# A change to a kernel

A Trainium2 kernel in raw Bass. Each change is traced through the code before it is run; then its result is given, and at the end why.

## The inputs

From the reference program:

~~~python
D_MODEL = 2048
BATCH = 1
SEQ = 256
DEPTH = 1
DEC_BATCH = 8
DEC_SEQ = 1
PAST_LEN = 2048
PAGE_SIZE = 128
CONV_W = 4
SSD_HEAD_DIM = 64
SSD_INNER = D_MODEL // 2
SSD_HEADS = SSD_INNER // SSD_HEAD_DIM
SSD_GROUPS = 2
SSD_HPG = SSD_HEADS // SSD_GROUPS
SSD_STATE = 128
SSD_CHUNK = 128
SSD_CONV_DIM = SSD_INNER + 2 * SSD_GROUPS * SSD_STATE
GDN_DK = 128
GDN_DV = 128
GDN_VDIM = D_MODEL // 2
GDN_HEADS = GDN_VDIM // GDN_DV
GDN_CHUNK = 64
GDN_CONV_DIM = GDN_HEADS * (2 * GDN_DK + GDN_DV)
D_MIX = SSD_INNER + GDN_VDIM
IN_SPLITS = (SSD_INNER, SSD_CONV_DIM, SSD_HEADS, GDN_CONV_DIM, GDN_HEADS, GDN_HEADS, GDN_VDIM)
IN_DIM = SSD_INNER + SSD_CONV_DIM + SSD_HEADS + GDN_CONV_DIM + 2 * GDN_HEADS + GDN_VDIM
PEER_HEADS = 8
PEER_NKEYS = 128
PEER_EXPERTS = PEER_NKEYS * PEER_NKEYS
PEER_DKEY = 256
PEER_TOPK = 16
PEER_BLOCK = 128
EPS = 1e-6
kernel_name = "hymba_ssd_gdn_peer_adaln_step"
~~~

The reference program's inputs, by name, type and shape:

~~~text
x_prompt: float32 [1, 256, 2048]
x_sample: float32 [8, 1, 2048]
c_prompt: float32 [1, 2048]
c_sample: float32 [8, 2048]
state_ssd: float32 [1, 8, 16, 64, 128]
state_ssd_conv: float32 [1, 8, 3, 1536]
state_gdn: float32 [1, 8, 8, 128, 128]
state_gdn_conv: float32 [1, 8, 3, 3072]
w_ada: float32 [1, 2048, 12288]
b_ada: float32 [1, 12288]
norm1_w: float32 [1, 2048]
norm2_w: float32 [1, 2048]
w_in: float32 [1, 2048, 6688]
ssd_conv_w: float32 [1, 4, 1536]
ssd_conv_b: float32 [1, 1536]
ssd_dt_bias: float32 [1, 16]
ssd_A_log: float32 [1, 16]
ssd_D: float32 [1, 16]
ssd_norm_w: float32 [1, 1024]
gdn_conv_w: float32 [1, 4, 3072]
gdn_dt_bias: float32 [1, 8]
gdn_A_log: float32 [1, 8]
gdn_norm_w: float32 [1, 128]
w_out: float32 [1, 2048, 2048]
peer_w_q: float32 [1, 2048, 2048]
peer_sub_keys: float32 [1, 8, 2, 128, 128]
peer_u: float32 [1, 16384, 2048]
peer_v: float32 [1, 16384, 2048]
final_norm_w: float32 [2048]
~~~

## The kernel

This version passes the check below. Parts that the changes do not touch are left out, as marked.

~~~python
from contextlib import ExitStack
import concourse.bass as bass
from concourse import mybir
ALU = mybir.AluOpType
ACT = mybir.ActivationFunctionType
F32 = mybir.dt.float32
F32R = mybir.dt.float32r
BF16 = mybir.dt.bfloat16
U32 = mybir.dt.uint32
SB = 56280
AX = mybir.AxisListType.X
P = 128
D = 2048
KT = D // P
TP, TS = 256, 8
T = TP + TS
NC = 9
CH = 128
HS, HG = 16, 8
CT = 36
TQ, TK, TV, TX, TB, TC = 0, 8, 16, 24, 32, 34
RAW = 3 + TP + 4 * TS
CV = RAW - 3
EPS = 1e-6
LV = 7
TOPK = 16
TILES = ((TP, TS), (0, P), (P, P))
GT = 11
NG = T // GT
EARLY = 10
QE = 32
GDN_STEPS = 12
SLOTS = 4
N_ADA1, N_CONV, N_GATE, N_ADA2, N_OUT, N_Q, N_U = 32, CT, 16, 64, 16, 16, 128
T_CONV = N_ADA1
T_GATE = T_CONV + N_CONV
T_ADA2 = T_GATE + N_GATE
T_OUT = T_ADA2 + N_ADA2
T_REST = T_ADA2 + 48
T_Q = T_OUT + N_OUT
T_U = T_Q + N_Q
L_OUT = N_CONV + N_GATE
L_Q = L_OUT + N_OUT
L_E = L_Q + N_Q
class Steps:
    def __init__(self, eng, sem):
        self.eng, self.sem, self.base, self.k = eng, sem, 0, 0
    def mark(self, ins):
        ins.then_inc(self.sem, 1)
        self.k += 1
    def settle(self):
        self.eng.wait_ge(self.sem, self.base + self.k)
    def link(self, ins):
        self.mark(ins)
        self.settle()
    def enter(self, i, per):
        self.out, self.per, self.k = self.base + self.k, per, 0
        self.base = i * per + self.out
    def leave(self, count):
        assert self.k == self.per, (self.k, self.per)
        self.base, self.k = self.out + count * self.per, 0
def build(nc, a, o):
    with ExitStack() as ctx:
        sem_of = {}
        def sem(name):
            if name not in sem_of:
                sem_of[name] = ctx.enter_context(nc.semaphore(name))
            return sem_of[name]
        ps = ctx.enter_context(nc.psum_tensor("ps", [P, 8, 512], F32))
# ... lines 70 to 86 left out
        def take(*dims, parts=P):
            n = 1
            for d in dims:
                n *= d
            off = left[0]
            left[0] += n + (n % 2)
            return view(off, *dims, parts=parts)
        def take_r(*dims):
            off = left[0]
            n = 1
            for d in dims:
                n *= d
            left[0] += n
            v = view(off, *dims, of=F32R)
            return v, v.bitcast(F32)
        def take_b(*dims):
            n = 1
            for d in dims:
                n *= d
            off = left[0]
            left[0] += (n + 3) // 4 * 2
            return view(off, *dims, of=BF16)
        wring = take(SLOTS, KT, P)
        hT = take(KT, T)
        mod = take(96, NC)
# ... lines 112 to 114 left out
        ident, ones, tri = cst[:, 0:128], cst[:, 128:256], cst[:, 256:384]
        iota = cst[:, 384:512]
        lvl = cst[:, 512:512 + LV * 128].rearrange("p (l i) -> p l i", l=LV)
        epsc = cst[:, 512 + LV * 128:512 + LV * 128 + 2]
# ... lines 119 to 122 left out
        def pview(n):
            v = par[:, po[0]:po[0] + n]
            po[0] += n
            return v
        n1w, n2w, fnw, bada = pview(16), pview(16), pview(16), pview(96)
# ... lines 128 to 131 left out
        sqb = take(4, T)
        nrm = take(2, T)
        xT_off = left[0]
        xT = take(KT, T)
        base = left[0]
        TKB = (6, 0, 4)
# ... lines 138 to 142 left out
        BR = take(32, TP)
# ... lines 144 to 170 left out
        hTl = view(hT_off, KT, T, of=F32R)
        mixl = view(left[0], KT, T, of=F32R)
        tail_off = left[0]
        SR = view(left[0], 32, 3, TS)
        adasb = view(left[0] + 768, 512)
        h1h, h1h_f = take_r(KT, T)
# ... lines 177 to 197 left out
        BC = take(2, 4 * 128)
# ... lines 199 to 213 left out
        G = take(2 * QE, T)
# ... lines 215 to 219 left out
        acc = take(KT, T)
        hTh, hTh_f = take_r(KT, T)
# ... lines 222 to 254 left out
        def _(sp):
            landed = [sem(f"w_landed{s}") for s in range(SLOTS)]
            gemm_done = sem("gemm_done")
            sp.dma_start(cT, a["condT"]).then_inc(sem("ld_cond"), 16)
            lo_ready = sem("lo_ready")
            def tiles(src, free, n0, count, t0=0, first=0):
                with sp.Fori(first, count // SLOTS) as i:
                    for s in range(SLOTS):
                        sp.wait_ge(free, i * SLOTS + (n0 + s - SLOTS + 1))
                        sp.dma_start(wring[:, s, :, :], src[i * SLOTS + (t0 + s)]).then_inc(landed[s], 16)
            def four(src, free, n0, t0=0):
                for s in range(SLOTS):
                    sp.wait_ge(free, n0 + s - SLOTS + 1)
                    sp.dma_start(wring[:, s, :, :], src[t0 + s]).then_inc(landed[s], 16)
            for s in range(SLOTS):
                sp.dma_start(wring[:, s, :, :], a["w_ada"][s]).then_inc(landed[s], 16)
                if s == 0:
                    sp.dma_start(cst, a["consts"]).then_inc(sem("ld_const"), 16)
                    sp.dma_start(par, a["params"]).then_inc(sem("ld_par"), 16)
                if s == 1:
                    sp.dma_start(xT, a["xT"]).then_inc(sem("ld_x"), 16)
                if s == 2:
                    sp.dma_start(wsm, a["w_small"]).then_inc(sem("ld_wsm"), 16)
                    sp.dma_start(csi, a["conv_state"]).then_inc(sem("ld_csi"), 16)
            tiles(a["w_ada"], gemm_done, 0, N_ADA1, first=1)
            four(a["w_in"], gemm_done, T_CONV)
            tiles(a["w_in"], lo_ready, 0, N_CONV + N_GATE, first=1)
            four(a["w_ada"], lo_ready, L_OUT, t0=N_ADA1)
            tiles(a["w_ada"], gemm_done, T_ADA2, N_ADA2, t0=N_ADA1, first=1)
            four(a["w_out"], gemm_done, T_OUT)
            tiles(a["w_out"], lo_ready, L_OUT, N_OUT, first=1)
            tiles(a["w_q"], lo_ready, L_Q, N_Q)
            with sp.Fori(0, N_U // SLOTS) as i:
                for half, src in enumerate((a["peer_u"], a["peer_v"])):
                    for s in range(SLOTS):
                        sp.wait_ge(lo_ready, i * (2 * SLOTS) + (L_E + SLOTS * half + s - SLOTS + 1))
                        sp.dma_start(wring[:, s, :, :], src[i * SLOTS + s]).then_inc(landed[s], 16)
            sp.wait_ge(sem("coef_ready"), N_U + 2)
            sp.wait_ge(sem("x1_stored"), 16)
            sp.dma_start(xT, a["x1_dram"]).then_inc(sem("x1_back"), 16)
            sp.wait_ge(sem("y_ready"), 1)
            sp.dma_start(o["yT"], hT).then_inc(sem("y_stored"), 16)
            sp.wait_ge(sem("y_stored"), 16)
        @block.tensor
        def _(pe):
            landed = [sem(f"w_landed{s}") for s in range(SLOTS)]
            gemm_done = sem("gemm_done")
            sq_n = [0]
            norms = [0]
            def mm(out, l, r, start=True, stop=True):
                return pe.matmul(out, l, r, start=start, stop=stop)
            def tr(out, in_):
                return pe.transpose(out, in_, ident[0:in_.shape[0], 0:in_.shape[0]])
            def tile(out, b, n, high, low):
                pe.wait_ge(sem("hi_ready"), n + 1)
                for k in range(KT):
                    mm(out, whi[:, b, k, :], high[:, k, :], k == 0, False)
                    mm(out, whi[:, b, k, :], low[:, k, :], False, False)
                pe.wait_ge(sem("lo_ready"), n + 1)
                for k in range(KT):
                    last = mm(out, wlo[:, b, k, :], high[:, k, :], False, k == KT - 1)
                last.then_inc(gemm_done, 1)
            def norm(count):
                k = norms[0]
                norms[0] += 1
                if k >= 2:
                    pe.wait_ge(sem("norm_sqrt"), k - 1)
                for j in range(count):
                    n = sq_n[0]
                    sq_n[0] += 1
                    pe.wait_ge(sem("sq_ready"), n + 1)
                    mm(ps[:, 4 + k % 2, 0:T], ones, sqb[:, n % 4, :], j == 0, j == count - 1
                       ).then_inc(sem("sq_used"), 1)
            pe.sem_inc(sem("v_done"), 1)
            pe.sem_inc(sem("g_ps"), 2)
            pe.wait_ge(sem("cond_ready"), 1)
            pe.wait_ge(sem("ld_const"), 16)
            def ada_part(s):
                for j in range(4):
                    last = pe.matmul(ps[32 * j:32 * j + 32, 6, :], sT[:, 4 * s + j, :],
                                     wring[:, s, :, :].rearrange("p (k c) n -> p k (c n)", k=4)[:, j, :],
                                     start=s == 0, stop=s == SLOTS - 1, tile_position=(0, 32 * j))
                last.then_inc(gemm_done, 1)
            def ada_turn(n, col):
                pe.wait_ge(sem("ada_sb"), n)
                for j in range(4):
                    last = mm(ps[:, 7, bass.ds(col + j * NC, NC)], adasb[:, j * P:(j + 1) * P], sel)
                last.then_inc(sem("ada_ps"), 1)
            with pe.Fori(0, N_ADA1 // SLOTS) as i:
                for s in range(SLOTS):
                    pe.wait_ge(landed[s], i * 16 + 16)
                    ada_part(s)
                ada_turn(i + 1, i * (SLOTS * NC))
            norm(KT)
            pe.wait_ge(sem("h_ready"), 1)
            pe.wait_ge(sem("ld_wsm"), 16)
            for k in range(KT):
                last = mm(ps[0:32, 6, 0:T], wsm[:, k, :], hT[:, k, :], k == 0, k == KT - 1)
            last.then_inc(sem("small_done"), 1)
            pe.wait_ge(sem("hl_ready"), 4)
            with pe.Fori(0, N_CONV // SLOTS) as i:
                for s in range(SLOTS):
                    pe.wait_ge(sem("raw_ready"), i * (3 * SLOTS) + 3 * (s + 1))
                    tile(ps[:, s, 0:T], s % 2, i * SLOTS + s, h1h, hTl)
# ... lines 359 to 431 left out
            def ada(i, j):
                s, n = j % SLOTS, j // SLOTS
                pe.wait_ge(landed[s], i * 48 + (T_ADA2 // SLOTS * 16 + 16 * n + 16))
                if s == 0 and n:
                    ada_turn(i * 3 + (N_ADA1 // SLOTS + n), (n - 1) * (SLOTS * NC))
                ada_part(s)
# ... lines 438 to 511 left out
            def ada_rest(g):
                for s in range(SLOTS):
                    pe.wait_ge(landed[s], 16 * (T_REST // SLOTS + g + 1))
                    ada_part(s)
                ada_turn((T_REST - T_ADA2 + N_ADA1) // SLOTS + g + 1, g * SLOTS * NC)
# ... lines 517 to 540 left out
            pe.wait_ge(sem("hl_ready"), 8)
# ... lines 542 to 552 left out
            def scores(t):
                t0, n = TILES[t]
                for j in range(16):
                    last = mm(ps[0:n, 4 * (t - 1) + j // 4, (j % 4) * 128:(j % 4 + 1) * 128],
                              qT[:, j, t0:t0 + n], sk[:, j, :])
                last.then_inc(sem("score_ps"), 1)
# ... lines 559 to 571 left out
            def turn(t):
                n = TILES[t][1]
                pe.wait_ge(sem("top_done"), t + 1)
                for j, v in enumerate((tkI1, tkI2, tkG)):
                    last = tr(ps[:, TKB[t], j * 128:j * 128 + n], v[0:n, :])
                last.then_inc(sem("tk_ps"), 1)
            def gate_group(n, b, bank):
                pe.wait_ge(sem("aoh_ready"), n + 1)
                pe.wait_ge(sem("boh_ready"), n + 1)
                pe.wait_ge(sem("g_copied"), n + 1)
                for j in range(GT):
                    for part in range(3):
                        last = mm(ps[:, bank + b, j * QE:(j + 1) * QE], Aoh[:, b, j, :], Boh[:, b, j, part, :],
                                  part == 0, part == 2)
                last.then_inc(sem("g_ps"), 1)
# ... lines 587 to 595 left out
            def expert_step(i, gates, g0):
                for s in range(SLOTS):
                    pe.wait_ge(sem("gelu_done"), i * SLOTS + s + 1)
                    tile(ps[:, s % 2, 0:T], s % 2, i * (2 * SLOTS) + (L_E + s), hTh, hTl)
                    if gates and s:
                        gate_group(g0 + gates[s - 1], gates[s - 1] % 2, 6)
                for q in range(4):
                    b, m = q % 2, i * (2 * SLOTS) + (L_E + SLOTS + q)
                    pe.wait_ge(sem("hi_ready"), m + 1)
                    for e in range(SLOTS):
                        if q == 0:
                            pe.wait_ge(sem("coef_ready"), i * SLOTS + (e + 3))
                        for d in range(4):
                            if e == 0:
                                pe.wait_ge(sem("v_added"), i * KT + (4 * q + d + 1))
                            mm(ps[:, 2 + d, 0:T], whi[:, b, 4 * e + d, :], chi[:, e, :], e == 0, False)
                            mm(ps[:, 2 + d, 0:T], whi[:, b, 4 * e + d, :], clo[:, e, :], False, False)
                    pe.wait_ge(sem("lo_ready"), m + 1)
                    for d in range(4):
                        for e in range(SLOTS):
                            last = mm(ps[:, 2 + d, 0:T], wlo[:, b, 4 * e + d, :], chi[:, e, :], False, e == SLOTS - 1)
                        last.then_inc(sem("v_done"), 1)
            with pe.Fori(0, 12) as i2:
                expert_step(i2 * 2, (0, 1, 2), i2 * 6 + NG)
                expert_step(i2 * 2 + 1, (3, 4, 5), i2 * 6 + NG)
            with pe.Fori(24, 32) as i:
                expert_step(i, None, None)
            norm(KT)
        @block.scalar
        def _(act):
            gemm_done = sem("gemm_done")
            sq_n = [0]
            norms = [0]
            s_act = Steps(act, sem("act_steps"))
            def square(src):
                n = sq_n[0]
                sq_n[0] += 1
                if n >= 4:
                    act.wait_ge(sem("sq_used"), n - 3)
                act.activation(sqb[:, n % 4, :], src, ACT.Square).then_inc(sem("sq_ready"), 1)
            def root(scale, bias):
                k = norms[0]
                norms[0] += 1
                act.wait_ge(sem("sq_used"), root_at.pop(0))
                if k >= 2:
                    act.wait_ge(sem("norm_free"), k - 1)
                act.activation(nrm[:, k % 2, :], ps[:, 4 + k % 2, 0:T], ACT.Sqrt, scale=scale, bias=bias
                               ).then_inc(sem("norm_sqrt"), 1)
            root_at = []
            def squares(srcs):
                for x in srcs:
                    square(x)
                root_at.append(sq_n[0])
            act.sem_inc(sem("raw_ready"), 3 * SLOTS)
            act.sem_inc(sem("zg_ready"), SLOTS)
            act.sem_inc(sem("q_ready"), SLOTS)
            act.sem_inc(sem("gelu_done"), 2)
            act.sem_inc(sem("g_copied"), 2)
            act.sem_inc(sem("cv_ready"), 8)
            act.sem_inc(sem("gdn_free"), 1)
            act.wait_ge(sem("ld_cond"), 16)
            act.wait_ge(sem("s_zero"), 1)
            act.activation(sT[:, :, 0:NC], cT, ACT.Silu).then_inc(sem("cond_ready"), 1)
            with act.Fori(0, N_ADA1 // SLOTS) as i:
                act.wait_ge(gemm_done, i * SLOTS + SLOTS)
                act.copy(adasb, ps[:, 6, :]).then_inc(sem("ada_sb"), 1)
            act.wait_ge(sem("ld_const"), 16)
            act.wait_ge(sem("ld_x"), 16)
            squares([xT[:, k, :] for k in range(KT)])
            root(1.0 / D, epsc[:, 0:1])
            act.wait_ge(sem("small_done"), 1)
            act.wait_ge(sem("abs_ready"), 1)
            act.activation(sgr, ps[0:32, 6, 0:T], ACT.Sigmoid).then_inc(sem("sg_ready"), 1)
            act.wait_ge(sem("ld_par"), 16)
            act.activation(rbias2[:, 0:1], ralog, ACT.Exp).then_inc(sem("sg_ready"), 1)
            act.wait_ge(sem("abs_ready"), 1)
            act.activation(abr, abr, ACT.Exp, scale=-1.0).then_inc(sem("exp_ready"), 1)
            act.wait_ge(sem("ld_csi"), 16)
            act.wait_ge(sem("raw_zero"), 1)
            def high(slot, lands, done, b=None):
                if done is not None:
                    act.wait_ge(gemm_done, done)
                act.wait_ge(sem(f"w_landed{slot}"), lands)
                act.copy(whi[:, slot % 2], wring[:, slot]).then_inc(sem("hi_ready"), 1)
            def high_h(k, dst):
                act.wait_ge(sem("h_ready"), k)
                for j in range(0, KT, 4):
                    act.copy(dst[:, j:j + 4], hT[:, j:j + 4]).then_inc(sem("hth_ready"), 1)
            def high_after(i, s, t0):
                high((s + 2) % SLOTS, i * 16 + (t0 // SLOTS * 16 + 16 + 16 * ((s + 2) // SLOTS)), None)
            high_h(1, h1h)
            for s in range(2):
                high(s, T_CONV // SLOTS * 16 + 16, None)
            with act.Fori(0, N_CONV // SLOTS) as i:
                for s in range(SLOTS):
                    samp = raw[:, s, 3 + TP:RAW].rearrange("p (b w) -> p b w", w=4)
                    act.wait_ge(gemm_done, i * SLOTS + (T_CONV + s + 1))
                    act.copy(raw[:, s, 3:3 + TP], ps[:, s, 0:TP]).then_inc(sem("raw_ready"), 1)
                    act.copy(samp[:, :, 3], ps[:, s, TP:T]).then_inc(sem("raw_ready"), 1)
                    act.copy(samp[:, :, 0:3], csi[:, i * SLOTS + s, :, :]).then_inc(sem("raw_ready"), 1)
                    act.wait_ge(sem("raw_ready"), i * (3 * SLOTS) + 3 * (SLOTS + s + 1))
                    act.copy(cso[:, i * SLOTS + s, 0, :], raw[:, s, TP:TP + 3]).then_inc(sem("cso_ready"), 1)
                    act.copy(cso[:, i * SLOTS + s, 1:9, :], samp[:, :, 1:4]).then_inc(sem("cso_ready"), 1)
                    high_after(i, s, T_CONV)
                    act.wait_ge(sem("conv_done"), i * SLOTS + s + 1)
                    act.activation(cv[:, i * SLOTS + s, 0:TP], cac[:, s, 0:TP], ACT.Silu,
                                   bias=convb[:, bass.ds(i * SLOTS + s, 1)]).then_inc(sem("cv_ready"), 1)
                    act.activation(cv[:, i * SLOTS + s, TP:T],
                                   cac[:, s, 3 + TP:3 + TP + 29:4],
                                   ACT.Silu, bias=convb[:, bass.ds(i * SLOTS + s, 1)]).then_inc(sem("cv_ready"), 1)
            def gates(i, more):
                for s in range(SLOTS):
                    act.wait_ge(gemm_done, i * SLOTS + (T_GATE + s + 1))
                    act.activation(zg[:, bass.ds(i * SLOTS + s, 1), :], ps[:, s:s + 1, 0:T], ACT.Silu
                                   ).then_inc(sem("zg_ready"), 1)
                    if s < 2 or more:
                        high_after(i, s, T_GATE)
# ... lines 713 to 728 left out
            act.wait_ge(sem("bt_ps"), 1)
            act.copy(Bt.rearrange("p c n -> p (c n)"), ps[:, 7, :]).then_inc(sem("bt_ready"), 1)
            act.wait_ge(sem("m_sub"), 1)
            act.activation(Mb, Mb, ACT.Exp).then_inc(sem("m_exp"), 1)
# ... lines 733 to 747 left out
            with act.Fori(0, 4) as i:
# ... lines 749 to 756 left out
                def ada_copy(n):
                    act.wait_ge(gemm_done, i * 12 + (T_ADA2 + 4 * n))
                    if n > 1:
                        act.wait_ge(sem("ada_ps"), i * 3 + (N_ADA1 // SLOTS + n - 1))
                    act.copy(adasb, ps[:, 6, :]).then_inc(sem("ada_sb"), 1)
                for l in range(1, LV):
                    act.wait_ge(sem("x_ps"), i * LV + (l + 1))
                    if l > 1:
                        act.wait_ge(sem("tt_ps"), i * (LV - 1) + (l - 1))
                    act.copy(Xb.rearrange("p a t -> p (a t)"), ps[:, 0, :]).then_inc(sem("x_ready"), 1)
                    if l in (1, 4):
                        ada_copy((l + 2) // 3)
# ... lines 769 to 773 left out
                act.wait_ge(sem("s_ps"), i * 2 + 1)
                act.copy(S1.rearrange("p h t -> p (h t)"), ps[:, 1, 0:256]).then_inc(sem("s_ready"), 1)
                act.wait_ge(sem("vn_ps"), i * 2 + 2)
                act.copy(vn4[:, :, 1, :], ps[:, 0, 0:256].rearrange("p (h t) -> p h t", h=2)
                         ).then_inc(sem("vn_ready"), 1)
            def ada_rest(g):
                act.wait_ge(gemm_done, T_REST + SLOTS * (g + 1))
                act.wait_ge(sem("ada_ps"), (T_REST - T_ADA2 + N_ADA1) // SLOTS + g)
                act.copy(adasb, ps[:, 6, :]).then_inc(sem("ada_sb"), 1)
            ada_rest(0)
            act.wait_ge(sem("ygate_ready"), 1)
# ... lines 785 to 789 left out
            act.wait_ge(sem("vrow_ps"), 1)
            act.copy(vrow, ps[0:64, 3, 0:128]).then_inc(sem("vrow_ready"), 1)
            act.wait_ge(sem("o_ready"), 1)
            for h in range(HG):
# ... lines 794 to 797 left out
            act.wait_ge(sem("mix_ready"), 1)
            act.copy(mixh[:, 0:8], cv[:, TX:TX + 8, :]).then_inc(sem("mixh_ready"), 1)
            act.wait_ge(sem("mix_ready"), 2)
            act.copy(mixh[:, 8:16], cv[:, TQ:TQ + 8, :]).then_inc(sem("mixh_ready"), 1)
            def high_next(i, s, t0):
                high((s + 1) % SLOTS, i * 16 + (t0 // SLOTS * 16 + 16 + 16 * ((s + 1) // SLOTS)),
                     i * SLOTS + (t0 + s))
            high(0, T_OUT // SLOTS * 16 + 16, None)
            with act.Fori(0, N_OUT // SLOTS) as i:
                for s in range(SLOTS):
                    high_next(i, s, T_OUT)
            act.wait_ge(sem("x1_done"), N_OUT + SLOTS)
            squares([xT[:, k, :] for k in range(KT)])
            root(1.0 / D, epsc[:, 0:1])
            act.wait_ge(sem("gst_stored"), 128)
            high_h(2, hTh)
            with act.Fori(0, N_Q // SLOTS) as i:
                for s in range(SLOTS):
                    high_next(i, s, T_Q)
                    act.wait_ge(gemm_done, i * SLOTS + (T_Q + s + 1))
                    act.copy(qT[:, i * SLOTS + s, :], ps[:, s, 0:T]).then_inc(sem("q_ready"), 1)
            def finish(t):
                t0, n = TILES[t]
                c = cvv[0:64, 0:1] if t == 0 else cvv
                act.wait_ge(sem("cv_sub"), t + 1)
                act.activation(c, c, ACT.Exp).then_inc(sem("cv_exp"), 1)
                act.wait_ge(sem("tk_ps"), t + 1)
                for j, v in enumerate((i1T, i2T, gT)):
                    act.copy(v[:, t0:t0 + n], ps[:, TKB[t], j * 128:j * 128 + n]).then_inc(sem("tk_ready"), 1)
            def gate_copy(n, b, quarter, t0, bank=6):
                act.wait_ge(sem("g_ps"), n + 3)
                act.copy(G[:, bass.ds(quarter, QE), bass.ds(t0, GT)].rearrange("p a t -> p t a"),
                         ps[:, bank + b, 0:GT * QE].rearrange("p (t a) -> p t a", t=GT)).then_inc(sem("g_copied"), 1)
            def split(i, j):
                if j == 1:
                    act.wait_ge(sem("v_done"), i * KT + 1)
                elif j and j <= SLOTS + 1:
                    act.wait_ge(gemm_done, i * SLOTS + (T_U + j - 1))
                elif j:
                    act.wait_ge(sem("v_done"), i * KT + (4 * (j - SLOTS - 1) + 1))
                high(j % SLOTS, i * 32 + (T_U // SLOTS * 16 + 16 * (j // SLOTS) + 16), None)
# ... lines 839 to 845 left out
            with act.Fori(EARLY // 2, NG // 2) as i:
                for b in range(2):
                    gate_copy(i * 2 + b, b, 0, i * (2 * GT) + b * GT, 2)
            def expert_step(i, groups, g0, quarter, t0, end=False):
                for s in range(SLOTS):
                    split(i, s + 1)
                    act.wait_ge(gemm_done, i * SLOTS + (T_U + s + 1))
                    act.wait_ge(sem("coef_ready"), i * SLOTS + (s + 1))
                    act.activation(craw[:, s % 2, :], ps[:, s % 2, 0:T], ACT.Gelu).then_inc(sem("gelu_done"), 1)
                    if groups and s:
                        g = groups[s - 1]
                        gate_copy(g0 + g, g % 2, quarter, t0 + g * GT)
                for q in range(3 if end else 4):
                    split(i, SLOTS + q + 1)
            for q in range(3):
                if q:
                    act.wait_ge(sem("coef_ready"), q * QE + 2)
                with act.Fori(0, 4) as i2:
                    at = (i2 * 6 + (NG * (q + 1)), (1 - q % 2) * QE, i2 * (6 * GT))
                    expert_step(i2 * 2 + 8 * q, (0, 1, 2), *at)
                    expert_step(i2 * 2 + (8 * q + 1), (3, 4, 5), *at)
            with act.Fori(24, 31) as i:
                expert_step(i, None, None, None, None)
            expert_step(31, None, None, None, None, end=True)
            act.wait_ge(sem("x2_ready"), 1)
            squares([xT[:, k, :] for k in range(KT)])
            root(1.0 / D, epsc[:, 0:1])
        @block.vector
        def _(dve):
            gemm_done = sem("gemm_done")
            st = Steps(dve, sem("dve_steps"))
            norms = [0]
            link = st.link
            def tt(out, x, y, op):
                return dve.tensor_tensor(out, x, y, op)
            def ts(out, x, s1, s2, op0, op1=ALU.bypass):
                return dve.tensor_scalar(out, x, s1, s2, op0, op1)
            def stt(out, x, s, y, op0, op1):
                return dve.scalar_tensor_tensor(out=out, in0=x, scalar=s, in1=y, op0=op0, op1=op1)
            def inv_root():
                k = norms[0]
                norms[0] += 1
                dve.wait_ge(sem("norm_sqrt"), k + 1)
                link(dve.reciprocal(nrm[:, k % 2, :], nrm[:, k % 2, :]))
                return nrm[:, k % 2, :]
            def over(v, n, at=1):
                return v.unsqueeze(at).broadcast_to(list(v.shape[:at]) + [n] + list(v.shape[at:]))
            dve.memset(sT[:, :, NC:32], 0.0).then_inc(sem("s_zero"), 1)
            dve.sem_inc(sem("x1_done"), SLOTS)
            dve.sem_inc(sem("v_added"), 4)
            dve.memset(raw[:, :, 0:3], 0.0).then_inc(sem("raw_zero"), 1)
            dve.wait_ge(sem("ld_par"), 16)
            dve.wait_ge(sem("ld_const"), 16)
            def modulated(w, sh, sc, k):
                link(stt(mod[:, sc:sc + KT, :], mod[:, sc:sc + KT, :], 1.0, over(w, NC, 2), ALU.add, ALU.mult))
                r = inv_root()
                link(tt(hT, xT, over(r, KT), ALU.mult))
                for j in range(KT):
                    st.mark(ts(hT[:, j, 0:TP], hT[:, j, 0:TP], mod[:, sc + j, 0:1], mod[:, sh + j, 0:1],
                               ALU.mult, ALU.add))
                link(tt(hT[:, :, TP:T], hT[:, :, TP:T], mod[:, sc:sc + KT, 1:NC], ALU.mult))
                tt(hT[:, :, TP:T], hT[:, :, TP:T], mod[:, sh:sh + KT, 1:NC], ALU.add).then_inc(sem("h_ready"), 1)
                dve.wait_ge(sem("h_ready"), k)
                dve.engine_nop().then_inc(sem("norm_free"), 1)
            dve.wait_ge(sem("ada_ps"), N_ADA1 // SLOTS)
            link(tt(mod[:, 0:32, :], ps[:, 7, 0:32 * NC].rearrange("p (n c) -> p n c", c=NC),
                    over(bada[:, 0:32], NC, 2), ALU.add))
            modulated(n1w, 0, 16, 1)
            dve.wait_ge(sem("small_done"), 1)
            link(ts(xbr, ps[0:32, 6, 0:T], rbias, None, ALU.add))
            stt(abr, xbr, -1.0, xbr, ALU.mult, ALU.max).then_inc(sem("abs_ready"), 1)
            dve.wait_ge(sem("exp_ready"), 1)
            link(ts(z1r, abr, 2.0, None, ALU.add))
            link(dve.reciprocal(z1r, z1r))
            link(tt(z1r, z1r, abr, ALU.mult))
            link(tt(z2r, z1r, z1r, ALU.mult))
            link(ts(polyr, z2r, 1.0 / 17, None, ALU.mult))
# ... lines 923 to 927 left out
            dve.wait_ge(sem("sg_ready"), 2)
            link(ts(dAr, spr, rbias2[:, 0:1], -1.0, ALU.mult, ALU.mult))
            link(dve.tensor_copy(smp[:, 8:16], spr[:, TP:T]))
            dve.tensor_copy(smp[:, 16:24], sgr[:, TP:T]).then_inc(sem("small_rows"), 1)
            dve.wait_ge(sem("small_rows"), 1)
            dve.sem_inc(sem("dA_ready"), 1)
            def low(n, slot):
                dve.wait_ge(sem("hi_ready"), n + 1)
                tt(wlo[:, slot % 2], wring[:, slot], whi_f[:, slot % 2], ALU.subtract).then_inc(sem("lo_ready"), 1)
            def low_h(k, high):
                for j in range(0, KT, 4):
                    dve.wait_ge(sem("hth_ready"), 4 * k + j // 4 + 1)
                    tt(hTl[:, j:j + 4], hT[:, j:j + 4], high[:, j:j + 4], ALU.subtract).then_inc(sem("hl_ready"), 1)
            low_h(0, h1h_f)
            low(0, 0)
            low(1, 1)
            with dve.Fori(0, N_CONV // SLOTS) as i:
                st.enter(i, 3 * SLOTS)
                for s in range(SLOTS):
                    w = lambda j: convw[:, bass.ds(i * (4 * SLOTS) + (4 * s + j), 1)]
                    dve.wait_ge(sem("raw_ready"), i * (3 * SLOTS) + 3 * (SLOTS + s + 1))
                    dve.wait_ge(sem("cv_ready"), i * (2 * SLOTS) + 2 * (s + 1))
                    link(ts(cac[:, s, :], raw[:, s, 0:CV], w(0), None, ALU.mult))
# ... lines 951 to 988 left out
            def decay(c):
                link(tt(Mb, BR[:, 0:HS, c * CH:(c + 1) * CH], over(cst2[:, c, 0:HS], CH, 2), ALU.subtract))
                ts(Mb, Mb, 0.0, None, ALU.min).then_inc(sem("m_sub"), 1)
# ... lines 992 to 1035 left out
                def sample_sum(c):
                    dve.wait_ge(sem("stm_ready"), i * 2 + (c + 1))
                    dve.tensor_reduce(ysm[:, bass.ds(i * 2 + c, 1), :].rearrange("p b t -> p (b t)"),
                                      stm.rearrange("p (t n) -> p t n", n=128), AX, ALU.add
                                      ).then_inc(sem("ysm_ready"), 1)
# ... lines 1041 to 1155 left out
            for h in range(HG):
                r = inv_root()
                v = cv[:, TQ + h, :]
                stt(v, v, onw[:, 0:1], r, ALU.mult, ALU.mult).then_inc(sem("norm_free"), 1)
            dve.wait_ge(sem("norm_free"), norms[0])
            tt(cv[:, TQ:TQ + 8, :], cv[:, TQ:TQ + 8, :], zg[:, 8:16, :], ALU.mult).then_inc(sem("mix_ready"), 1)
# ... lines 1162 to 1166 left out
            low(L_OUT, 0)
            dve.wait_ge(sem("ada_ps"), (N_ADA1 + N_ADA2) // SLOTS)
            link(tt(mod[:, 80:96, :], ps[:, 7, 0:16 * NC].rearrange("p (n c) -> p n c", c=NC),
                    over(bada[:, 80:96], NC, 2), ALU.add))
            G1 = 32
            for half in range(2):
                with dve.Fori(0, 2) as i:
                    st.enter(i, 2 * SLOTS)
                    for s in range(SLOTS):
                        n = i * SLOTS + (8 * half + s)
                        low(i * SLOTS + (L_OUT + 8 * half + s + 1), (s + 1) % SLOTS)
                        dve.wait_ge(gemm_done, i * SLOTS + (T_OUT + 8 * half + s + 1))
                        st.mark(stt(xT[:, n, 0:TP], ps[:, s, 0:TP], mod[:, n + G1, 0:1], xT[:, n, 0:TP],
                                    ALU.mult, ALU.add))
                        link(tt(gtmp[:, s, :], ps[:, s, TP:T], mod[:, n + G1, 1:NC], ALU.mult))
                        tt(xT[:, n, TP:T], xT[:, n, TP:T], gtmp[:, s, :], ALU.add).then_inc(sem("x1_done"), 1)
                        if s == 0:
                            dve.wait_ge(sem("ld_gvb"), i * 16 + (32 * half + 16))
                        for p in range(4):
                            pair = gst[half][:, i * 16 + (4 * s + p), :]
                            stt(pair, gvb[:, 4 * s + p, :],
                                cv[:, i * 2 + (TK + 4 * half + s // 2), TP + (4 * s + p) % 8:TP + (4 * s + p) % 8 + 1],
                                pair, ALU.mult, ALU.add).then_inc(sem("gst_ready"), 1)
                st.leave(2)
            dve.wait_ge(sem("x1_done"), N_OUT + SLOTS)
            dve.wait_ge(sem("gst_stored"), 128)
            modulated(n2w, 48, 64, 2)
            low_h(1, hTh_f)
            with dve.Fori(0, N_Q // SLOTS) as i:
                for s in range(SLOTS):
                    low(i * SLOTS + (L_Q + s + 1), (s + 1) % SLOTS)
            dve.wait_ge(sem("x1_stored"), 16)
            link(dve.memset(Qs, 0.0))
            dve.wait_ge(sem("q_ready"), N_Q + SLOTS)
            for j in range(16):
                at = (j % 2) * 64 + (j // 2) * TS
                st.mark(dve.tensor_copy(Qs[:, j, at:at + TS], qT[:, j, TP:T]))
# ... lines 1204 to 1207 left out
                def stage(ops):
                    for it in items:
                        for op in ops:
                            st.mark(op(*it))
                    if between:
                        between.pop(0)()
                    st.settle()
# ... lines 1215 to 1265 left out
            def gate_parts(t0, n, ready):
                dve.wait_ge(sem("tk_ready"), ready)
                for part in range(3):
                    link(dve.tensor_copy(gp[:, t0:t0 + n, part], gT[:, t0:t0 + n]))
                    if part < 2:
                        link(tt(gT[:, t0:t0 + n], gT[:, t0:t0 + n], gp[:, t0:t0 + n, part], ALU.subtract))
                dve.sem_inc(sem("gp_ready"), 1)
            def one_hots(n, b, quarter, t0):
                dve.wait_ge(sem("g_ps"), n + 1)
                tt(Soh[:, b], over(iota[:, quarter * QE:(quarter + 1) * QE], GT),
                   over(i2T[:, bass.ds(t0, GT)], QE, 2), ALU.is_equal).then_inc(sem("soh_ready"), 1)
                tt(Aoh[:, b], over(iota, GT), over(i1T[:, bass.ds(t0, GT)], P, 2), ALU.is_equal
                   ).then_inc(sem("aoh_ready"), 1)
            def early(*groups):
                def go():
                    for g in groups:
                        one_hots(g, g % 2, 0, g * GT)
                return go
            prompt(1)
            prompt(2, ((lambda: gate_parts(0, P, 6), early(0, 1), early(2, 3), early(4, 5)),
                       (early(6), early(7), early(8), early(9))))
            dve.memset(acc, 0.0).then_inc(sem("acc_zero"), 1)
            dve.wait_ge(sem("acc_zero"), 1)
            dve.sem_inc(sem("coef_ready"), 2)
            gate_parts(TP, TS, 3)
            gate_parts(P, P, 9)
            def split(i, j):
                low(i * (2 * SLOTS) + (L_E + j), j % SLOTS)
            with dve.Fori(EARLY // 2, NG // 2) as i:
                for b in range(2):
                    one_hots(i * 2 + b, b, 0, i * (2 * GT) + b * GT)
            def expert_step(i, groups, g0, quarter, t0, col, end=False):
                def oh(j):
                    if groups:
                        g = groups[j]
                        one_hots(g0 + g, g % 2, quarter + 1, t0 + g * GT)
                for s in range(SLOTS):
                    split(i, s + 1)
                    if s < 3:
                        oh(s)
                    c, g = craw[:, s % 2, :], G[:, col + s, :]
                    dve.wait_ge(sem("gelu_done"), i * SLOTS + (s + 3))
                    st.mark(tt(chi[:, s, :], c, g, ALU.mult))
                    link(tt(c, c, g, ALU.mult))
                    tt(clo[:, s, :], c, chi_f[:, s, :], ALU.subtract).then_inc(sem("coef_ready"), 1)
                for q in range(4):
                    if not (end and q == 3):
                        split(i, SLOTS + q + 1)
                    dve.wait_ge(sem("v_added"), i * KT + (4 * q + 4))
                    for d in range(4):
                        dve.wait_ge(sem("v_done"), i * KT + (4 * q + d + 2))
                        tt(acc[:, 4 * q + d, :], acc[:, 4 * q + d, :], ps[:, 2 + d, 0:T], ALU.add
                           ).then_inc(sem("v_added"), 1)
            for q in range(4):
                dve.wait_ge(sem("g_copied"), NG * (q + 1) + 2)
                half = (q % 2) * QE
                if q < 3:
                    with dve.Fori(0, 4) as i2:
                        st.enter(i2, 16)
                        g0 = i2 * 6 + NG * (q + 1)
                        expert_step(i2 * 2 + 8 * q, (0, 1, 2), g0, q, i2 * (6 * GT), i2 * 8 + half)
                        expert_step(i2 * 2 + (8 * q + 1), (3, 4, 5), g0, q, i2 * (6 * GT), i2 * 8 + (half + 4))
                    st.leave(4)
                else:
                    with dve.Fori(0, 7) as i:
                        st.enter(i, 8)
                        expert_step(i + 24, None, None, None, None, i * 4 + half)
                    st.leave(7)
                    expert_step(31, None, None, None, None, 28 + half, end=True)
            dve.wait_ge(sem("x1_back"), 16)
            dve.wait_ge(sem("v_added"), N_U // SLOTS * KT + 4)
            G2 = 80
            for j in range(KT):
                st.mark(stt(xT[:, j, 0:TP], acc[:, j, 0:TP], mod[:, G2 + j, 0:1], xT[:, j, 0:TP], ALU.mult, ALU.add))
            link(tt(acc[:, :, TP:T], acc[:, :, TP:T], mod[:, G2:G2 + KT, 1:NC], ALU.mult))
            link(tt(xT[:, :, TP:T], xT[:, :, TP:T], acc[:, :, TP:T], ALU.add))
            dve.sem_inc(sem("x2_ready"), 1)
            r = inv_root()
            for j in range(KT):
                st.mark(stt(hT[:, j, :], xT[:, j, :], fnw[:, j:j + 1], r, ALU.mult, ALU.mult))
            st.settle()
            dve.sem_inc(sem("y_ready"), 1)
        @block.gpsimd
        def _(pool):
            def tt(out, x, y, op):
                return pool.tensor_tensor(out, x, y, op)
            def over(v, n, at=1):
                return v.unsqueeze(at).broadcast_to(list(v.shape[:at]) + [n] + list(v.shape[at:]))
            pst = Steps(pool, sem("pool_steps"))
            pool.sem_inc(sem("s2_free"), 1)
            pool.wait_ge(sem("smp_exp"), 1)
# ... lines 1357 to 1393 left out
                def level(l):
                    if l >= 2:
                        pool.wait_ge(sem("x_ps"), i * LV + (l - 1))
                        pool.wait_ge(sem("t_ready"), i * (2 * LV) + 1)
                    tt((Bm0, Bm1)[l % 2], LT, over(lvl[:, l, :], 4), ALU.mult).then_inc(sem("b_ready"), 1)
                def column(v, c):
                    return v[:, :, bass.ds(i * 2 + c, 1)].rearrange("p t o -> p (t o)")
                def g4(v):
                    return v.rearrange("p (g t n) -> p g t n", g=2, n=128)
# ... lines 1403 to 1460 left out
            def gate_rows(n, b, t0):
                pool.wait_ge(sem("soh_ready"), n + 1)
                tt(Boh[:, b], over(Soh[:, b], 3, 2), over(gp[:, bass.ds(t0, GT), :], QE, 3), ALU.mult
                   ).then_inc(sem("boh_ready"), 1)
# ... lines 1465 to 1477 left out
def kernel(**inputs):
# ... lines 1479 to 1483 left out
    def feat(v):
        return np.ascontiguousarray(v.reshape(v.shape[0], -1, P).transpose(2, 1, 0))
    def wtiles(w):
        return np.ascontiguousarray(w.reshape(KT, P, -1, P).transpose(2, 1, 0, 3))
# ... lines 1488 to 1528 left out
    a = {k[3:]: nc.dram_tensor(k, v.shape, F32, kind="ExternalInput").ap() for k, v in arrays.items()}
    for k, shape in scratch.items():
        a[k] = nc.dram_tensor(k, shape, F32, kind="Internal").ap()
    o = {k: nc.dram_tensor(f"out_{k}", shape, F32, kind="ExternalOutput").ap() for k, shape in outs.items()}
# ... lines 1533 to 1542 left out
~~~

## The check

Each version is built for the chip and then run in the instruction-level simulator with its race detector on. The run must end, and the outputs must be finite and agree with the reference within bounds. A version can fail by a data race, a semaphore race, a deadlock, NaN or inf, wrong values, a read of memory that it has not written, or a refusal by the build. The simulator fills memory that was never written with NaN and refuses most reads of bytes that still belong to an earlier tile.

## Change 1, to the kernel above

~~~diff
--- before.py
+++ after.py
@@ -292,9 +292,10 @@
             sp.wait_ge(sem("coef_ready"), N_U + 2)
             sp.wait_ge(sem("x1_stored"), 16)
             sp.dma_start(xT, a["x1_dram"]).then_inc(sem("x1_back"), 16)
-            sp.wait_ge(sem("y_ready"), 1)
-            sp.dma_start(o["yT"], hT).then_inc(sem("y_stored"), 16)
-            sp.wait_ge(sem("y_stored"), 16)
+            for j in range(0, KT, 4):
+                sp.wait_ge(sem("y_ready"), j // 4 + 1)
+                sp.dma_start(o["yT"][:, j:j + 4], hT[:, j:j + 4]).then_inc(sem("y_stored"), 16)
+            sp.wait_ge(sem("y_stored"), 64)
         @block.tensor
         def _(pe):
             landed = [sem(f"w_landed{s}") for s in range(SLOTS)]
@@ -314,7 +315,7 @@
                 for k in range(KT):
                     last = mm(out, wlo[:, b, k, :], high[:, k, :], False, k == KT - 1)
                 last.then_inc(gemm_done, 1)
-            def norm(count):
+            def norm(count, bank=4):
                 k = norms[0]
                 norms[0] += 1
                 if k >= 2:
@@ -323,7 +324,7 @@
                     n = sq_n[0]
                     sq_n[0] += 1
                     pe.wait_ge(sem("sq_ready"), n + 1)
-                    mm(ps[:, 4 + k % 2, 0:T], ones, sqb[:, n % 4, :], j == 0, j == count - 1
+                    mm(ps[:, bank + k % 2, 0:T], ones, sqb[:, n % 4, :], j == 0, j == count - 1
                        ).then_inc(sem("sq_used"), 1)
             pe.sem_inc(sem("v_done"), 1)
             pe.sem_inc(sem("g_ps"), 2)
@@ -340,13 +341,16 @@
                 for j in range(4):
                     last = mm(ps[:, 7, bass.ds(col + j * NC, NC)], adasb[:, j * P:(j + 1) * P], sel)
                 last.then_inc(sem("ada_ps"), 1)
-            with pe.Fori(0, N_ADA1 // SLOTS) as i:
-                for s in range(SLOTS):
-                    pe.wait_ge(landed[s], i * 16 + 16)
-                    ada_part(s)
-                ada_turn(i + 1, i * (SLOTS * NC))
+            def ada_first(first, last):
+                with pe.Fori(first, last) as i:
+                    for s in range(SLOTS):
+                        pe.wait_ge(landed[s], i * 16 + 16)
+                        ada_part(s)
+                    ada_turn(i + 1, i * (SLOTS * NC))
+            ada_first(0, 4)
             norm(KT)
-            pe.wait_ge(sem("h_ready"), 1)
+            ada_first(4, N_ADA1 // SLOTS)
+            pe.wait_ge(sem("h_ready"), 4)
             pe.wait_ge(sem("ld_wsm"), 16)
             for k in range(KT):
                 last = mm(ps[0:32, 6, 0:T], wsm[:, k, :], hT[:, k, :], k == 0, k == KT - 1)
@@ -620,7 +624,8 @@
                 expert_step(i2 * 2 + 1, (3, 4, 5), i2 * 6 + NG)
             with pe.Fori(24, 32) as i:
                 expert_step(i, None, None)
-            norm(KT)
+            pe.wait_ge(sem("gelu_done"), N_U + 2)
+            norm(KT, bank=0)
         @block.scalar
         def _(act):
             gemm_done = sem("gemm_done")
@@ -633,13 +638,13 @@
                 if n >= 4:
                     act.wait_ge(sem("sq_used"), n - 3)
                 act.activation(sqb[:, n % 4, :], src, ACT.Square).then_inc(sem("sq_ready"), 1)
-            def root(scale, bias):
+            def root(scale, bias, bank=4):
                 k = norms[0]
                 norms[0] += 1
                 act.wait_ge(sem("sq_used"), root_at.pop(0))
                 if k >= 2:
                     act.wait_ge(sem("norm_free"), k - 1)
-                act.activation(nrm[:, k % 2, :], ps[:, 4 + k % 2, 0:T], ACT.Sqrt, scale=scale, bias=bias
+                act.activation(nrm[:, k % 2, :], ps[:, bank + k % 2, 0:T], ACT.Sqrt, scale=scale, bias=bias
                                ).then_inc(sem("norm_sqrt"), 1)
             root_at = []
             def squares(srcs):
@@ -656,13 +661,16 @@
             act.wait_ge(sem("ld_cond"), 16)
             act.wait_ge(sem("s_zero"), 1)
             act.activation(sT[:, :, 0:NC], cT, ACT.Silu).then_inc(sem("cond_ready"), 1)
-            with act.Fori(0, N_ADA1 // SLOTS) as i:
-                act.wait_ge(gemm_done, i * SLOTS + SLOTS)
-                act.copy(adasb, ps[:, 6, :]).then_inc(sem("ada_sb"), 1)
+            def ada_first(first, last):
+                with act.Fori(first, last) as i:
+                    act.wait_ge(gemm_done, i * SLOTS + SLOTS)
+                    act.copy(adasb, ps[:, 6, :]).then_inc(sem("ada_sb"), 1)
+            ada_first(0, 4)
             act.wait_ge(sem("ld_const"), 16)
             act.wait_ge(sem("ld_x"), 16)
             squares([xT[:, k, :] for k in range(KT)])
             root(1.0 / D, epsc[:, 0:1])
+            ada_first(4, N_ADA1 // SLOTS)
             act.wait_ge(sem("small_done"), 1)
             act.wait_ge(sem("abs_ready"), 1)
             act.activation(sgr, ps[0:32, 6, 0:T], ACT.Sigmoid).then_inc(sem("sg_ready"), 1)
@@ -678,12 +686,12 @@
                 act.wait_ge(sem(f"w_landed{slot}"), lands)
                 act.copy(whi[:, slot % 2], wring[:, slot]).then_inc(sem("hi_ready"), 1)
             def high_h(k, dst):
-                act.wait_ge(sem("h_ready"), k)
                 for j in range(0, KT, 4):
+                    act.wait_ge(sem("h_ready"), 4 * k + j // 4 + 1)
                     act.copy(dst[:, j:j + 4], hT[:, j:j + 4]).then_inc(sem("hth_ready"), 1)
             def high_after(i, s, t0):
                 high((s + 2) % SLOTS, i * 16 + (t0 // SLOTS * 16 + 16 + 16 * ((s + 2) // SLOTS)), None)
-            high_h(1, h1h)
+            high_h(0, h1h)
             for s in range(2):
                 high(s, T_CONV // SLOTS * 16 + 16, None)
             with act.Fori(0, N_CONV // SLOTS) as i:
@@ -810,7 +818,7 @@
             squares([xT[:, k, :] for k in range(KT)])
             root(1.0 / D, epsc[:, 0:1])
             act.wait_ge(sem("gst_stored"), 128)
-            high_h(2, hTh)
+            high_h(1, hTh)
             with act.Fori(0, N_Q // SLOTS) as i:
                 for s in range(SLOTS):
                     high_next(i, s, T_Q)
@@ -867,9 +875,12 @@
             with act.Fori(24, 31) as i:
                 expert_step(i, None, None, None, None)
             expert_step(31, None, None, None, None, end=True)
-            act.wait_ge(sem("x2_ready"), 1)
-            squares([xT[:, k, :] for k in range(KT)])
-            root(1.0 / D, epsc[:, 0:1])
+            for j in range(0, KT, 4):
+                act.wait_ge(sem("x2_ready"), j // 4 + 1)
+                for k in range(j, j + 4):
+                    square(xT[:, k, :])
+            root_at.append(sq_n[0])
+            root(1.0 / D, epsc[:, 0:1], bank=0)
         @block.vector
         def _(dve):
             gemm_done = sem("gemm_done")
@@ -896,21 +907,27 @@
             dve.memset(raw[:, :, 0:3], 0.0).then_inc(sem("raw_zero"), 1)
             dve.wait_ge(sem("ld_par"), 16)
             dve.wait_ge(sem("ld_const"), 16)
-            def modulated(w, sh, sc, k):
+            def modulated(w, sh, sc, k, piece=None):
                 link(stt(mod[:, sc:sc + KT, :], mod[:, sc:sc + KT, :], 1.0, over(w, NC, 2), ALU.add, ALU.mult))
                 r = inv_root()
-                link(tt(hT, xT, over(r, KT), ALU.mult))
-                for j in range(KT):
-                    st.mark(ts(hT[:, j, 0:TP], hT[:, j, 0:TP], mod[:, sc + j, 0:1], mod[:, sh + j, 0:1],
-                               ALU.mult, ALU.add))
-                link(tt(hT[:, :, TP:T], hT[:, :, TP:T], mod[:, sc:sc + KT, 1:NC], ALU.mult))
-                tt(hT[:, :, TP:T], hT[:, :, TP:T], mod[:, sh:sh + KT, 1:NC], ALU.add).then_inc(sem("h_ready"), 1)
-                dve.wait_ge(sem("h_ready"), k)
+                for g in range(0, KT, 4):
+                    link(tt(hT[:, g:g + 4], xT[:, g:g + 4], over(r, 4), ALU.mult))
+                    for j in range(g, g + 4):
+                        st.mark(ts(hT[:, j, 0:TP], hT[:, j, 0:TP], mod[:, sc + j, 0:1], mod[:, sh + j, 0:1],
+                                   ALU.mult, ALU.add))
+                    hs = hT[:, g:g + 4, TP:T]
+                    link(tt(hs, hs, mod[:, sc + g:sc + g + 4, 1:NC], ALU.mult))
+                    tt(hs, hs, mod[:, sh + g:sh + g + 4, 1:NC], ALU.add).then_inc(sem("h_ready"), 1)
+                    if g and piece:
+                        piece(g - 4)
+                if piece:
+                    piece(KT - 4)
+                dve.wait_ge(sem("h_ready"), 4 * k + 4)
                 dve.engine_nop().then_inc(sem("norm_free"), 1)
             dve.wait_ge(sem("ada_ps"), N_ADA1 // SLOTS)
             link(tt(mod[:, 0:32, :], ps[:, 7, 0:32 * NC].rearrange("p (n c) -> p n c", c=NC),
                     over(bada[:, 0:32], NC, 2), ALU.add))
-            modulated(n1w, 0, 16, 1)
+            modulated(n1w, 0, 16, 0)
             dve.wait_ge(sem("small_done"), 1)
             link(ts(xbr, ps[0:32, 6, 0:T], rbias, None, ALU.add))
             stt(abr, xbr, -1.0, xbr, ALU.mult, ALU.max).then_inc(sem("abs_ready"), 1)
@@ -934,11 +951,11 @@
             def low(n, slot):
                 dve.wait_ge(sem("hi_ready"), n + 1)
                 tt(wlo[:, slot % 2], wring[:, slot], whi_f[:, slot % 2], ALU.subtract).then_inc(sem("lo_ready"), 1)
-            def low_h(k, high):
-                for j in range(0, KT, 4):
-                    dve.wait_ge(sem("hth_ready"), 4 * k + j // 4 + 1)
-                    tt(hTl[:, j:j + 4], hT[:, j:j + 4], high[:, j:j + 4], ALU.subtract).then_inc(sem("hl_ready"), 1)
-            low_h(0, h1h_f)
+            def low_h(k, high, j):
+                dve.wait_ge(sem("hth_ready"), 4 * k + j // 4 + 1)
+                tt(hTl[:, j:j + 4], hT[:, j:j + 4], high[:, j:j + 4], ALU.subtract).then_inc(sem("hl_ready"), 1)
+            for j in range(0, KT, 4):
+                low_h(0, h1h_f, j)
             low(0, 0)
             low(1, 1)
             with dve.Fori(0, N_CONV // SLOTS) as i:
@@ -1190,8 +1207,7 @@
                 st.leave(2)
             dve.wait_ge(sem("x1_done"), N_OUT + SLOTS)
             dve.wait_ge(sem("gst_stored"), 128)
-            modulated(n2w, 48, 64, 2)
-            low_h(1, hTh_f)
+            modulated(n2w, 48, 64, 1, lambda j: low_h(1, hTh_f, j))
             with dve.Fori(0, N_Q // SLOTS) as i:
                 for s in range(SLOTS):
                     low(i * SLOTS + (L_Q + s + 1), (s + 1) % SLOTS)
@@ -1316,6 +1332,18 @@
                         dve.wait_ge(sem("v_done"), i * KT + (4 * q + d + 2))
                         tt(acc[:, 4 * q + d, :], acc[:, 4 * q + d, :], ps[:, 2 + d, 0:T], ALU.add
                            ).then_inc(sem("v_added"), 1)
+                    if end and q:
+                        x2(q - 1)
+            def x2(q):
+                G2 = 80
+                dve.wait_ge(sem("x1_back"), 16)
+                dve.wait_ge(sem("v_added"), (N_U // SLOTS - 1) * KT + 4 * q + 8)
+                for j in range(4 * q, 4 * q + 4):
+                    st.mark(stt(xT[:, j, 0:TP], acc[:, j, 0:TP], mod[:, G2 + j, 0:1], xT[:, j, 0:TP],
+                                ALU.mult, ALU.add))
+                four = slice(4 * q, 4 * q + 4)
+                link(tt(acc[:, four, TP:T], acc[:, four, TP:T], mod[:, G2 + 4 * q:G2 + 4 * q + 4, 1:NC], ALU.mult))
+                tt(xT[:, four, TP:T], xT[:, four, TP:T], acc[:, four, TP:T], ALU.add).then_inc(sem("x2_ready"), 1)
             for q in range(4):
                 dve.wait_ge(sem("g_copied"), NG * (q + 1) + 2)
                 half = (q % 2) * QE
@@ -1332,19 +1360,13 @@
                         expert_step(i + 24, None, None, None, None, i * 4 + half)
                     st.leave(7)
                     expert_step(31, None, None, None, None, 28 + half, end=True)
-            dve.wait_ge(sem("x1_back"), 16)
-            dve.wait_ge(sem("v_added"), N_U // SLOTS * KT + 4)
-            G2 = 80
-            for j in range(KT):
-                st.mark(stt(xT[:, j, 0:TP], acc[:, j, 0:TP], mod[:, G2 + j, 0:1], xT[:, j, 0:TP], ALU.mult, ALU.add))
-            link(tt(acc[:, :, TP:T], acc[:, :, TP:T], mod[:, G2:G2 + KT, 1:NC], ALU.mult))
-            link(tt(xT[:, :, TP:T], xT[:, :, TP:T], acc[:, :, TP:T], ALU.add))
-            dve.sem_inc(sem("x2_ready"), 1)
+                    x2(3)
             r = inv_root()
             for j in range(KT):
                 st.mark(stt(hT[:, j, :], xT[:, j, :], fnw[:, j:j + 1], r, ALU.mult, ALU.mult))
-            st.settle()
-            dve.sem_inc(sem("y_ready"), 1)
+                if j % 4 == 3:
+                    st.settle()
+                    dve.sem_inc(sem("y_ready"), 1)
         @block.gpsimd
         def _(pool):
             def tt(out, x, y, op):
~~~

### Trace

Step 1. The hunks, in order.
- SP tail: `o["yT"]` is stored in four DMAs of four chunks each, on `y_ready` 1..4; final wait `y_stored` 64.
- PE `norm`: a bank argument, default 4.
- PE first ada loop: split 0..4 and 4..8 around `norm(KT)` (banks 6 and 7, `adasb`, bank 4); `h_ready` 4.
- PE tail: wait on `gelu_done`, then norm in bank 0.
- ACT `root` bank; ACT ada loop split alike; `high_h` waits per chunk; calls renumbered 0 and 1.
- ACT tail: squares per four chunks on `x2_ready` 1..4, root from bank 0.
- DVE `modulated`: four groups, four `h_ready` increments, optional `piece`; `low_h` per chunk.
- DVE tail: `x2(q)` inside the last expert step; `y_ready` four times.

Step 2. Ada split: can PE and ACT block each other? PE trips i=0..3 end with `ada_turn(4, 108)`, which waits `ada_sb` 4. ACT trip 3 waits `gemm_done` 16, copies, and increments `ada_sb` to 4. ACT then waits `ld_const` and `ld_x`, both issued in SP's opening loop, and squares. PE consumes with `sq_ready` n+1, while ACT waits `sq_used` n-3 from n=4, so the four slots of `sqb` rotate. Trip 4: PE waits `landed` 80 and writes bank 6; ACT waits `gemm_done` 20. Trip 7: `landed` 128, `gemm_done` 32, `ada_sb` 8, columns 252..287 of bank 7. The values equal those of the single loop because i keeps running.

Step 3. Is bank 6 or `adasb` overwritten too soon at the seam? PE has seen `ada_sb` 4 before trip 4 writes bank 6. ACT overwrites `adasb` only after `gemm_done` 20, raised by a matmul issued after trip 3's turn. The Trainium skill's TensorE page states that matmuls start and complete in program order, so the turn has read `adasb`. The norm writes bank 4 and `root` reads bank 4; the ada work stays in 6 and 7. DVE reads bank 7 after `ada_ps` 8. The small matmul overwrites bank 6 after `ada_sb` 8 has been seen in trip 7.

Step 4. First `modulated`, k=0. DVE waits `ada_ps` 8, then `norm_sqrt` 1; ACT issues `root` before its trips 4..7, so there is no cycle. Group g=0: the multiply of `xT[:, 0:4]` by `over(r, 4)`, shape [P,4,T], into `hT[:, 0:4]`, is linked. Four `ts` are marked, and the sample multiply is linked, which settles those `ts` too. The last add increments `h_ready`. Thus `h_ready` 1 covers both parts of chunks 0..3, and 4 covers all sixteen, the value PE needs. `mod[:, sh + g:sh + g + 4, 1:NC]` and `hs` are both [P,4,8]. The closing wait is 4*0+4 = 4.

Step 5. Counts of `h_ready`: 4 after the first call, 8 after the second. ACT `high_h(0)` waits 1,2,3,4; `high_h(1)` waits 5,6,7,8. `hth_ready` runs 1..4 then 5..8, matching `4 * k + j // 4 + 1` in `low_h`. `hl_ready` still reaches 4 and 8 for PE. Users of `h_ready` in lines left out, if any, cannot be judged.

Step 6. Second `modulated` with `piece`. At g=4 `piece(0)` waits `hth_ready` 5, for which ACT needs `h_ready` 5, raised at g=0. At g=12 `piece(8)` needs 7; after the loop `piece(12)` needs 8, and `h_ready` 8 was issued before it. ACT reaches `high_h(1)` after `gst_stored` 128, which DVE waits for independently. No cycle.

Step 7. Could `hTh` or `hTl` now overwrite bytes `modulated` still reads, namely later chunks of `xT`? The base offsets are left out. The old code wrote `hTh` and `hTl` before DVE's `dve.wait_ge(sem("x1_stored"), 16)`, with no visible wait on that store on ACT. An overlay on `xT` would already have collided with the store of x1. If `hTl` lies on `hT` itself at the same start, chunk j is replaced only after ACT copied it, as `hth_ready` shows, and later groups touch other chunks. The in-order write of chunk j is ordered through ACT's wait on `h_ready`. No overlap follows from the printed lines.

Step 8. `x2` in expert step 31. `v_added` starts at 4, so it is 500 on entry and 504 after q=0. At q=1, after its adds, `x2(0)` waits 31*16+8 = 504: chunks 0..3 are complete. `x2(1)` waits 508, `x2(2)` 512, and `x2(3)` 516, the final total. Each `x2(q)` touches only chunks 4q..4q+3 of `acc` and `xT`, disjoint from later adds.

Step 9. Can `x1_back` hang DVE at `x2(0)`? SP needs `coef_ready` 130. DVE adds 2 plus 4 per step, giving 130 after the s loop of step 31, before its q loop. SP's last weight wait is `lo_ready` 31*8 + L_E + 4 + 3 - 3 = L_E + 252; DVE's low at s=3 has index L_E + 252, so the count is L_E + 253. SP therefore reaches the reload without anything after `x2(0)`. The reload's point is unchanged, so no new overwrite of that region arises.

Step 10. ACT final squares. `x2_ready` comes from the last add on the sample columns; the `stt` marks were settled by the preceding `link`. ACT squares chunks 0..3 at count 1 while DVE updates other chunks. `root_at.append(sq_n[0])` replaces the append in `squares`, so `root` pops the right count. The marks outside a loop run after `st.leave(7)`, with base updated and k at 0.

Step 11. Bank 0 or 1 for the last norm: who reads it? The Gelu reads `ps[:, s % 2, 0:T]`. `gelu_done` starts at 2 and rises by 128 to 130, exactly `N_U + 2`. Step 31's own tiles precede the norm on PE. DVE may still be reading banks 2..5 for q=3, and the norm no longer touches them; an early norm in 4 or 5 would have met those reads. PE and ACT both use `0 + k % 2` with the same k. PE waits `sq_ready` only after issuing all `v_done` work, so there is no cycle.

Step 12. Output. After each fourth chunk DVE settles and increments `y_ready`; SP reads four chunks while DVE writes the next four, disjoint bytes. Four DMAs share `y_stored`, but the only wait is for the full 64; the Trainium skill's DMA page warns of partial counts on a shared semaphore, and no partial count is awaited. The slices of `hT` and `yT` agree in shape. The old hazard of hidden readers of `hT` closes with `norm_sqrt`, which follows all expert matmuls on PE.

Step 13. Weighing. No fault was met. The riskiest new access is the final norm in bank 0 or 1 during DVE's last adds, closed by `pe.wait_ge(sem("gelu_done"), N_U + 2)`. Some doubt remains over hidden overlays and hidden users of `h_ready`. The forecast is that the version passes.

Verdict before the run: it passes the check (chance of passing: 88 in 100).

### Result

The version passed the check.

## Why change 1 passed

A near version failed with a data race:

~~~text
PsumBankConflict: PSUM bank conflict (core 0): DVE READ(ps) and the earlier PE WRITE(ps) both use PSUM bank 4, partitions 0-31, and nothing orders them: the earlier instruction is PE instruction #20697 and engine DVE is only synchronized with PE instructions through #20689.
Prior Instruction I-4307 :  PE Matmult wait:S[sq_ready]>=68 out=[dt.float32@ps_set+2048:[[4096, 128], [1, 264]]] in=[dt.float32@sb6_54_set+792:[[1056, 128], [1, 264]], dt.float32@sb4_52_set+128:[[1435, 128], [1, 128]]] start_tensor_calc=False stop_tensor_calc=False tile_size=(128, 128) tile_position=(0, 0)  update:S[sq_used]++1
[cut]
~~~

From that version to this one:

~~~diff
--- before.py
+++ after.py
@@ -316,5 +316,5 @@
                     last = mm(out, wlo[:, b, k, :], high[:, k, :], False, k == KT - 1)
                 last.then_inc(gemm_done, 1)
-            def norm(count):
+            def norm(count, bank=4):
                 k = norms[0]
                 norms[0] += 1
@@ -325,5 +325,5 @@
                     sq_n[0] += 1
                     pe.wait_ge(sem("sq_ready"), n + 1)
-                    mm(ps[:, 4 + k % 2, 0:T], ones, sqb[:, n % 4, :], j == 0, j == count - 1
+                    mm(ps[:, bank + k % 2, 0:T], ones, sqb[:, n % 4, :], j == 0, j == count - 1
                        ).then_inc(sem("sq_used"), 1)
             pe.sem_inc(sem("v_done"), 1)
@@ -625,5 +625,6 @@
             with pe.Fori(24, 32) as i:
                 expert_step(i, None, None)
-            norm(KT)
+            pe.wait_ge(sem("gelu_done"), N_U + 2)
+            norm(KT, bank=0)
         @block.scalar
         def _(act):
@@ -638,5 +639,5 @@
                     act.wait_ge(sem("sq_used"), n - 3)
                 act.activation(sqb[:, n % 4, :], src, ACT.Square).then_inc(sem("sq_ready"), 1)
-            def root(scale, bias):
+            def root(scale, bias, bank=4):
                 k = norms[0]
                 norms[0] += 1
@@ -644,5 +645,5 @@
                 if k >= 2:
                     act.wait_ge(sem("norm_free"), k - 1)
-                act.activation(nrm[:, k % 2, :], ps[:, 4 + k % 2, 0:T], ACT.Sqrt, scale=scale, bias=bias
+                act.activation(nrm[:, k % 2, :], ps[:, bank + k % 2, 0:T], ACT.Sqrt, scale=scale, bias=bias
                                ).then_inc(sem("norm_sqrt"), 1)
             root_at = []
@@ -880,5 +881,5 @@
                     square(xT[:, k, :])
             root_at.append(sq_n[0])
-            root(1.0 / D, epsc[:, 0:1])
+            root(1.0 / D, epsc[:, 0:1], bank=0)
         @block.vector
         def _(dve):
~~~

The place most easily broken is the seam between the last expert step and the final norm. In step 31 DVE still adds `ps[:, 2 + d, 0:T]` (banks 2 to 5) for q=3, while `x2(0)` after q=1 has already let ACT square chunks 0..3. PE, once past its own q=3 matmuls, can then run the norm with no wait on DVE's q=3 adds.

In the near version that norm wrote `ps[:, 4 + k % 2, 0:T]`. The message names bank 4, a DVE read and a PE matmul waiting `sq_ready` 68; the read is likely q=3, d=2. Before the change nothing could collide: `x2_ready` rose only after `v_added` reached 516, when every add was done.

The passing version moves `norm` and `root` to `bank=0`, so bank 0 or 1, which DVE does not read there. The last printed reader of those banks is ACT's Gelu, and `pe.wait_ge(sem("gelu_done"), N_U + 2)` waits for all 128 of them (2 + 128 = 130).

The rule comes from the message and the Trainium skill's PSUM page: two engines on one bank and quadrant need ordering, whatever the addresses. The skill adds that the chip does not arbitrate; it raises `PSUM_COLLISION`. The near version on a chip: not run.

The trace in hindsight. Step 11 decided it: it names DVE's q=3 reads of "banks 2..5", says a norm in 4 or 5 would meet them, and closes bank 0 with `gelu_done` 130.



Recounted and right: `landed` 80 and 128, `v_added` 504, 508, 512 and 516, `coef_ready` 130, and SP's last `lo_ready` wait of L_E + 252 against a count of L_E + 253.

Step 7 rests on left-out offsets of `hTh` and `hT_off`, and step 11's shared k on norm calls partly left out. The pass, with the race detector on, settles in the simulator step 7's overlay doubt and step 13's doubt over hidden users of `h_ready`; it settles nothing about the chip.

To carry over. When a final reduction is released piece by piece instead of after the whole sum, recheck its PSUM bank against every engine still reading earlier partial results; the old all-done wait may have been the only ordering.
